# A change to a kernel

A Trainium2 kernel in Tile. Each change is traced through the code before it is run; then its result is given, and at the end why.

## The inputs

From the reference program:

~~~python
D_MODEL = 1024
BATCH = 1
SEQ = 2048
DEPTH = 2
N_A_LAYERS = DEPTH // 2
N_B_LAYERS = DEPTH - N_A_LAYERS
GLA_HEADS = 4
GLA_KEY_DIM = D_MODEL // 2
GLA_VAL_DIM = D_MODEL
GLA_HEAD_K = GLA_KEY_DIM // GLA_HEADS
GLA_HEAD_V = GLA_VAL_DIM // GLA_HEADS
GLA_GATE_RANK = 16
GLA_GATE_NORMALIZER = 16.0
GLA_CHUNK = 64
GLA_SPLITS = [GLA_KEY_DIM, 2 * GLA_KEY_DIM, 2 * GLA_KEY_DIM + GLA_VAL_DIM, 2 * GLA_KEY_DIM + 2 * GLA_VAL_DIM]
GLA_IN_DIM = 2 * GLA_KEY_DIM + 2 * GLA_VAL_DIM + GLA_GATE_RANK
SB_HEADS = 16
SB_HEAD_DIM = D_MODEL // SB_HEADS
SB_WIDTH = SB_HEADS * SB_HEAD_DIM
SB_QBLOCK = 128
RMS_EPS = 1e-6
kernel_name = 'yoco_gla_stickbreaking_adaln'
_first_inputs = setup_inputs
_narrow_inputs = setup_inputs
~~~

The reference program's inputs, by name, type and shape:

~~~text
x: float32 [1, 2048, 1024]
c: float32 [1, 1024]
norm_gain: float32 [2, 1024]
w_ada: float32 [2, 1024, 3072]
b_ada: float32 [2, 3072]
gla_w_in: float32 [1, 1024, 3088]
gla_w_gk2: float32 [1, 16, 512]
gla_b_gk: float32 [1, 512]
gla_o_gain: float32 [1, 256]
gla_w_out: float32 [1, 1024, 1024]
kv_gain: float32 [1024]
kv_w_ada: float32 [1024, 2048]
kv_b_ada: float32 [2048]
w_kv: float32 [1024, 2048]
sb_w_in: float32 [1, 1024, 2048]
sb_w_out: float32 [1, 1024, 1024]
final_gain: float32 [1024]
~~~

## The kernel

This version passes the check below. Lines that stand in the diff are not repeated here, as marked.

~~~python
from contextlib import ExitStack
import numpy as np
import concourse.bass as bass
import concourse.tile as tile
from concourse import mybir
from concourse._compat import with_exitstack
F32 = mybir.dt.float32
F32R = mybir.dt.float32r
AF = mybir.ActivationFunctionType
ALU = mybir.AluOpType
PSUM = bass.MemoryType.PSUM
DRAM = bass.MemoryType.DRAM
P = 128
D = 1024
KT = D // P
SEQ = 2048
TG = 512
NG = SEQ // TG
GH = 4
GV = 256
SBP = 8
EPS = 1e-6
GN = 16.0
QS = 128.0 ** -0.5
SCALE_B = 64.0 ** -0.5
@with_exitstack
# ... lines 27 to 41 stand in the diff
    def t4(name, shape, dt=F32):
        return m4.tile(shape, dt, tag="m4", name=name)
    def tact(name):
# ... lines 45 to 50 stand in the diff
                            fill=0.0, base=0, channel_multiplier=1)
    mean_d = cpool.tile([P, P], F32, tag="mean_d", name="mean_d")
    nc.vector.memset(mean_d, 1.0 / D)
    mean_v = cpool.tile([P, P], F32, tag="mean_v", name="mean_v")
    nc.vector.memset(mean_v, 1.0 / GV)
    ones = cpool.tile([P, 1], F32, tag="ones", name="ones")
    nc.vector.memset(ones, 1.0)
    epsc = cpool.tile([P, 1], F32, tag="epsc", name="epsc")
    nc.vector.memset(epsc, EPS)
    def vec(name, n):
        t = cpool.tile([P, n], F32, tag=name, name=f"v_{name}")
        nc.sync.dma_start(t, I[name])
        return t
    c_col = vec("c", KT)
    s_col = cpool.tile([P, KT], F32, tag="s_col", name="s_col")
    nc.scalar.activation(s_col, c_col, AF.Sigmoid)
    nc.vector.tensor_tensor(s_col, s_col, c_col, op=ALU.mult)
    b_ada = vec("b_ada", 48)
    norm_gain = vec("norm_gain", 16)
    kv_b_ada = vec("kv_b_ada", 16)
    kv_gain = vec("kv_gain", KT)
# ... lines 72 to 112 stand in the diff
        r = t2(f"r_{name}")
        q = t2(f"rq_{name}")
        nc.scalar.activation(r, ms, AF.Ln, bias=epsc)
        nc.scalar.activation(r, r, AF.Exp, scale=-0.5)
        nc.scalar.activation(q, r, AF.Square)
        nc.vector.scalar_tensor_tensor(q, ms, epsc, q, op0=ALU.add, op1=ALU.mult)
        nc.vector.tensor_scalar(q, q, -0.5, 1.5, op0=ALU.mult, op1=ALU.add)
        nc.vector.tensor_tensor(r, r, q, op=ALU.mult)
        return r
    def sumsq(name, xs):
        acc = t2(f"ss_{name}")
        for i, x in enumerate(xs):
            if i == 0:
                nc.scalar.activation(acc, x, AF.Square)
            else:
                s = t2(f"sq_{name}_{i}")
                nc.scalar.activation(s, x, AF.Square)
                nc.vector.tensor_tensor(acc, acc, s, op=ALU.add)
        return acc
    def split(dst, src):
        nc.scalar.activation(dst[:, 0], src, AF.Copy)
# ... lines 134 to 139 stand in the diff
                raw = wraw.tile([P, D], F32, tag="wraw", name=f"wa_{name}_{j}_{kt}")
                nc.sync.dma_start(raw, w[kt * P:(kt + 1) * P, (j0 + j) * D:(j0 + j + 1) * D])
                s = s_col[:, kt:kt + 1]
                if kt == 0:
# ... lines 144 to 155 stand in the diff
        return a, cond[:, 0:8]
# ... lines 157 to 163 stand in the diff
            t = t4(f"x_{g}_{i}", [P, 2, TG])
# ... lines 165 to 176 stand in the diff
            xn = t2(f"xn_{g}_{kt}")
            nc.vector.tensor_tensor(xn, xs[kt], r, op=ALU.mult)
            nc.scalar.activation(xn, xn, AF.Identity, bias=b[:, kt:kt + 1], scale=a[:, kt:kt + 1])
            split(h, xn)
            hs.append(h)
        return hs
    masks = t4("masks", [P, 2, TG])
    nc.gpsimd.memset(masks, 1.0)
    nc.gpsimd.memset(masks[:, 0].rearrange("p (c t) -> p c t", t=64)[:, :, 0:1], 0.0)
    nc.gpsimd.memset(masks[:, 1].rearrange("p (c t) -> p c t", t=128)[:, :, 0:1], 0.0)
    state = t4("state", [P, GH, GV])
    nc.gpsimd.memset(state, 0.0)
    lrw = cpool.tile([P, KT, 32], F32R, tag="lrw", name="lrw")
    gk2 = cpool.tile([32, 512], F32, tag="gk2", name="gk2")
    def gate_weights():
        raw = m2.tile([P, KT, 16], F32, tag="m2", name="lrw_raw")
        nc.sync.dma_start(raw, I["w_lr"])
        nc.scalar.activation(lrw[:, :, 0:16], raw, AF.Copy)
# ... lines 195 to 387 stand in the diff
        nc.vector.scalar_tensor_tensor(L.k[B, 0], pk[A], bk[A], L.k[A, 0].bitcast(F32),
# ... lines 389 to 405 stand in the diff
        L.v = t4(f"v2_{n}", [P, 4, 2, 2, 64], F32R)
# ... lines 407 to 499 stand in the diff
        for f in range(KT):
# ... lines 501 to 515 stand in the diff
def _blocks(w, n):
    w = np.asarray(w)
    return np.ascontiguousarray(w.reshape(KT, P, w.shape[1] // n, n).transpose(2, 1, 0, 3))
def _pair(a, b, n=P):
    return np.ascontiguousarray(np.concatenate([_blocks(a, n), _blocks(b, n)], axis=3))
def layout(inp):
    inp = {k: np.asarray(v) for k, v in inp.items()}
    wi = inp["gla_w_in"][0]
    kd = 512
    return {
        "x": np.ascontiguousarray(inp["x"][0].reshape(NG, TG, KT, P).transpose(0, 3, 2, 1)),
        "c": _col(inp["c"]),
        "b_ada": _col(inp["b_ada"]),
        "norm_gain": _col(inp["norm_gain"]),
        "kv_b_ada": _col(inp["kv_b_ada"]),
        "kv_gain": _col(inp["kv_gain"]),
        "final_gain": _col(inp["final_gain"]),
        "b_gk": _col(inp["gla_b_gk"]),
        "o_gain": _col(inp["gla_o_gain"]),
        "w_ada": inp["w_ada"],
        "kv_w_ada": inp["kv_w_ada"],
        "w_kq": _pair(wi[:, kd:2 * kd], wi[:, 0:kd]),
        "w_v": _blocks(wi[:, 2 * kd:2 * kd + D], 256),
        "w_g": _blocks(wi[:, 2 * kd + D:2 * kd + 2 * D], 256),
        "w_lr": _blocks(wi[:, 2 * kd + 2 * D:], 16)[0],
        "w_gk2": inp["gla_w_gk2"][0],
        "w_out0": _blocks(inp["gla_w_out"][0], 256),
        "w_kv": _pair(inp["w_kv"][:, :D], inp["w_kv"][:, D:]),
        "w_qg": _pair(inp["sb_w_in"][0][:, :D], inp["sb_w_in"][0][:, D:]),
        "w_out1": _blocks(inp["sb_w_out"][0], 256),
    }
def kernel(**inputs):
    import concourse.bacc as _bacc
    from concourse.bass_utils import run_bass_kernel_spmd as _run
    nc = _bacc.Bacc("TRN2", target_bir_lowering=False, num_devices=1)
    arrays, I = {}, {}
    for name, a in layout(inputs).items():
        arrays[f"in_{name}_dram"] = a = np.ascontiguousarray(a)
        I[name] = nc.dram_tensor(f"in_{name}_dram", a.shape, mybir.dt.from_np(a.dtype), kind="ExternalInput").ap()
    O = {"y": nc.dram_tensor("out_y_dram", (NG, P, KT, TG), F32, kind="ExternalOutput").ap()}
    with tile.TileContext(nc) as tc:
        yoco_kernel(tc, I, O)
    r = _run(nc, [arrays], core_ids=[0])
    y = r.results[0]["out_y_dram"]
    return np.ascontiguousarray(y.transpose(0, 3, 2, 1).reshape(1, SEQ, D))
~~~

## The check

Each version is built for the chip and then run in the instruction-level simulator with its race detector on. The run must end, and the outputs must be finite and agree with the reference within bounds. A version can fail by a data race, a semaphore race, a deadlock, NaN or inf, wrong values, a read of memory that it has not written, or a refusal by the build. The simulator fills memory that was never written with NaN and refuses most reads of bytes that still belong to an earlier tile. Tile gives a tile its slot at its first write; tiles of one tag take their slots in the order in which the code first writes them, while other ready work may be reordered; a deadlock over slots is found when the kernel is built. The race detector takes semaphore waits and drains, with what follows from them, as order. Queue order serves between TensorE's matmuls and transposes, except in the row-tile case below; on another engine it does not order a compute instruction's write after an earlier compute instruction's read, whatever the distance. It also counts as data races, when nothing orders them, two engines on one PSUM bank and 32-partition quadrant, reads included; two matmuls from different row tiles of one tiling mode into one bank and quadrant; and two Pool instructions in which different Q7 cores both read or both write the same 16 partitions, the cores being counted from each operand's start partition. A wait on an engine's compute instruction covers its earlier compute instructions. Most reads of SBUF or PSUM bytes last written under another tensor's name are refused, padding included.

## Change 1, to the kernel above

~~~diff
--- before.py
+++ after.py
@@ -27,15 +27,15 @@
 def yoco_kernel(ctx: ExitStack, tc: tile.TileContext, I: dict, O: dict):
     nc = tc.nc
     cpool = ctx.enter_context(tc.tile_pool(name="cpool", bufs=1))
-    act = ctx.enter_context(tc.tile_pool(name="act", bufs=14))
+    act = ctx.enter_context(tc.tile_pool(name="act", bufs=16))
     wraw = ctx.enter_context(tc.tile_pool(name="wraw", bufs=3))
     wsp = ctx.enter_context(tc.tile_pool(name="wsp", bufs=10))
     m4 = ctx.enter_context(tc.tile_pool(name="m4", bufs=12))
-    m2 = ctx.enter_context(tc.tile_pool(name="m2", bufs=20))
+    m2 = ctx.enter_context(tc.tile_pool(name="m2", bufs=18))
     pl = ctx.enter_context(tc.tile_pool(name="pl", bufs=2, space=PSUM))
-    pz = ctx.enter_context(tc.tile_pool(name="pz", bufs=3, space=PSUM))
+    pz = ctx.enter_context(tc.tile_pool(name="pz", bufs=2, space=PSUM))
     pw = ctx.enter_context(tc.tile_pool(name="pw", bufs=2, space=PSUM))
-    po = ctx.enter_context(tc.tile_pool(name="po", bufs=1, space=PSUM))
+    po = ctx.enter_context(tc.tile_pool(name="po", bufs=2, space=PSUM))
     dram = ctx.enter_context(tc.tile_pool(name="dram", bufs=1, space=DRAM))
     def t2(name, dt=F32):
         return m2.tile([P, TG], dt, tag="m2", name=name)
@@ -45,6 +45,7 @@
         return act.tile([P, 2, TG], F32R, tag="act", name=name)
     def bank(pool, name):
         return pool.tile([P, 512], F32, tag=pool.name, name=name)
+    ctx.enter_context(tc.manual_schedule(engines={mybir.EngineType.PE}))
     ident = cpool.tile([P, P], F32, tag="ident", name="ident")
     nc.gpsimd.memset(ident, 1.0)
     nc.gpsimd.affine_select(ident, ident, pattern=[[-1, P]], compare_op=ALU.is_equal,
@@ -72,41 +73,56 @@
     final_gain = vec("final_gain", KT)
     b_gk = vec("b_gk", GH)
     o_gain = vec("o_gain", 2)
-    def load_w(name, src, scale=None, bias_acc=None):
+    mods = {}
+    def load_half(name, src, hf):
+        raw = wraw.tile([P, 4, 256], F32, tag="wraw", name=f"wr_{name}_{hf}")
+        nc.sync.dma_start(raw, src[:, 4 * hf:4 * hf + 4, :])
+        hi = wsp.tile([P, 4, 256], F32R, tag="wsp", name=f"wh_{name}_{hf}")
+        lo = wsp.tile([P, 4, 256], F32R, tag="wsp", name=f"wl_{name}_{hf}")
+        return raw, hi, lo
+    def load_split(name, src):
         out = []
         for hf in range(2):
-            raw = wraw.tile([P, 4, 256], F32, tag="wraw", name=f"wr_{name}_{hf}")
-            nc.sync.dma_start(raw, src[:, 4 * hf:4 * hf + 4, :])
-            hi = wsp.tile([P, 4, 256], F32R, tag="wsp", name=f"wh_{name}_{hf}")
-            lo = wsp.tile([P, 4, 256], F32R, tag="wsp", name=f"wl_{name}_{hf}")
-            if scale is None:
-                nc.scalar.activation(hi, raw, AF.Copy)
-                nc.vector.tensor_tensor(lo, raw, hi.bitcast(F32), op=ALU.subtract)
-            else:
-                acc, shift = bias_acc
-                for j in range(4):
-                    kt = 4 * hf + j
-                    s = scale[:, kt:kt + 1]
-                    nc.scalar.activation(hi[:, j], raw[:, j], AF.Copy, scale=s)
-                    nc.vector.scalar_tensor_tensor(lo[:, j], raw[:, j], s, hi[:, j].bitcast(F32),
-                                                   op0=ALU.mult, op1=ALU.subtract)
-                    b = shift[:, kt:kt + 1]
-                    if kt == 0:
-                        nc.vector.tensor_scalar(acc, raw[:, j], b, None, op0=ALU.mult)
-                    else:
-                        nc.vector.scalar_tensor_tensor(acc, raw[:, j], b, acc,
-                                                       op0=ALU.mult, op1=ALU.add)
+            raw, hi, lo = load_half(name, src, hf)
+            nc.scalar.activation(hi, raw, AF.Copy)
+            nc.vector.tensor_tensor(lo, raw, hi.bitcast(F32), op=ALU.subtract)
+            out += [(hi[:, j], lo[:, j]) for j in range(4)]
+        return out
+    def load_scaled(name, src, out, mod, acc):
+        a, b = mod
+        for hf in range(2):
+            raw, hi, lo = load_half(name, src, hf)
+            out += [(hi[:, j], lo[:, j]) for j in range(4)]
             for j in range(4):
-                out.append((hi[:, j], lo[:, j]))
-        return out
-    def mm3(out, w, blk, x, n=KT):
-        for kt in range(n):
+                kt = 4 * hf + j
+                s = a[:, kt:kt + 1]
+                nc.scalar.activation(hi[:, j], raw[:, j], AF.Copy, scale=s)
+                nc.vector.scalar_tensor_tensor(lo[:, j], raw[:, j], s, hi[:, j].bitcast(F32),
+                                               op0=ALU.mult, op1=ALU.subtract)
+                s = b[:, kt:kt + 1]
+                if kt == 0:
+                    nc.vector.tensor_scalar(acc, raw[:, j], s, None, op0=ALU.mult)
+                else:
+                    nc.vector.scalar_tensor_tensor(acc, raw[:, j], s, acc, op0=ALU.mult, op1=ALU.add)
+                yield
+    def mm3(out, w, blk, x, order=range(KT), first=True, last=True):
+        end = len(order) - 1
+        for i, kt in enumerate(order):
             hi, lo = w[kt]
             hi = hi[:, blk * P:(blk + 1) * P]
             lo = lo[:, blk * P:(blk + 1) * P]
-            nc.tensor.matmul(out, hi, x[kt][:, 0], start=kt == 0, stop=False)
+            nc.tensor.matmul(out, hi, x[kt][:, 0], start=first and i == 0, stop=False)
             nc.tensor.matmul(out, hi, x[kt][:, 1], start=False, stop=False)
-            nc.tensor.matmul(out, lo, x[kt][:, 0], start=False, stop=kt == n - 1)
+            nc.tensor.matmul(out, lo, x[kt][:, 0], start=False, stop=last and i == end)
+            yield
+    def run(gen):
+        for _ in gen:
+            pass
+    def alongside(main, side, every=1):
+        for i, _ in enumerate(main):
+            if i % every == every - 1:
+                next(side, None)
+        run(side)
     def rstd(name, sq, mean):
         ms = bank(po, f"ms_{name}")
         nc.tensor.matmul(ms, mean, sq, start=True, stop=True)
@@ -134,6 +150,7 @@
         nc.vector.tensor_tensor(dst[:, 1], src, dst[:, 0].bitcast(F32), op=ALU.subtract)
     def ada(name, w, b, j0, n):
         cond = cpool.tile([P, 8 * n], F32, tag=f"cond_{name}", name=f"cond_{name}")
+        mods[name] = cond
         for j in range(n):
             acc = t4(f"aa_{name}_{j}", [P, D])
             for kt in range(KT):
@@ -144,12 +161,13 @@
                     nc.vector.tensor_scalar(acc, raw, s, None, op0=ALU.mult)
                 else:
                     nc.vector.scalar_tensor_tensor(acc, raw, s, acc, op0=ALU.mult, op1=ALU.add)
+                yield
             pc = bank(pl, f"pc_{name}_{j}")
             for f in range(8):
                 nc.tensor.matmul(pc[:, f:f + 1], acc[:, f * P:(f + 1) * P], ones, start=True, stop=True)
             nc.vector.tensor_tensor(cond[:, 8 * j:8 * j + 8], pc[:, 0:8],
                                     b[:, 8 * (j0 + j):8 * (j0 + j) + 8], op=ALU.add)
-        return cond
+            yield
     def modulation(name, gain, cond):
         a = cpool.tile([P, KT], F32, tag=f"a_{name}", name=f"a_{name}")
         nc.vector.scalar_tensor_tensor(a, cond[:, 8:16], 1.0, gain, op0=ALU.add, op1=ALU.mult)
@@ -157,7 +175,6 @@
     x1_d = [dram.tile([P, KT, TG], F32, tag=f"x1_{g}", name=f"x1_{g}") for g in range(NG)]
     xn_d = [dram.tile([P, KT, 2, TG], F32, tag=f"xn_{g}", name=f"xn_{g}") for g in range(NG)]
     og_d = [dram.tile([P, SBP, TG], F32, tag=f"og_{g}", name=f"og_{g}") for g in range(NG)]
-    mods = {}
     def load_x(g):
         xs = []
         for i in range(4):
@@ -165,12 +182,8 @@
             nc.sync.dma_start(t, I["x"][g][:, 2 * i:2 * i + 2, :])
             xs += [t[:, 0], t[:, 1]]
         return xs
-    def normed(g, xs):
-        r = rstd(f"x{g}", sumsq(f"x{g}", xs), mean_d)
-        if g == 0:
-            cond = ada("l0", I["w_ada"][0], b_ada, 0, 2)
-            mods["l0"] = modulation("l0", norm_gain[:, 0:8], cond)
-        a, b = mods["l0"]
+    def modulated(g, xs, r):
+        a, b = mods["l0m"]
         hs = []
         for kt in range(KT):
             h = tact(f"h_{g}_{kt}")
@@ -195,193 +208,273 @@
         nc.vector.tensor_tensor(lrw[:, :, 16:32], raw, lrw[:, :, 0:16].bitcast(F32), op=ALU.subtract)
         nc.sync.dma_start(gk2[0:16], I["w_gk2"])
         nc.sync.dma_start(gk2[16:32], I["w_gk2"])
-    def gla_gate(g, hs):
-        pr = bank(pl, f"plr_{g}")
+    def gate_low_rank(T):
+        pr = bank(po, f"plr_{T.g}")
         for kt in range(KT):
-            nc.tensor.matmul(pr[0:32], lrw[:, kt], hs[kt][:, 0], start=kt == 0, stop=False)
-            nc.tensor.matmul(pr[0:32], lrw[:, kt], hs[kt][:, 1], start=False, stop=kt == KT - 1)
-        lr = t2(f"lr_{g}")
-        nc.vector.tensor_copy(lr[0:32], pr[0:32])
-        return lr
-    def gla_head(g, h, hs, lr):
-        u = bank(pz, f"u_{g}_{h}")
-        nc.tensor.matmul(u, gk2[:, h * P:(h + 1) * P], lr[0:32], start=True, stop=True)
+            nc.tensor.matmul(pr[0:32], lrw[:, kt], T.hs[kt][:, 0], start=kt == 0, stop=False)
+            nc.tensor.matmul(pr[0:32], lrw[:, kt], T.hs[kt][:, 1], start=False, stop=kt == KT - 1)
+        T.lr = t2(f"lr_{T.g}")
+        nc.vector.tensor_copy(T.lr[0:32], pr[0:32])
+    def gate(T, h):
+        n = f"{T.g}_{h}"
+        u = bank(po, f"u_{n}")
+        nc.tensor.matmul(u, gk2[:, h * P:(h + 1) * P], T.lr[0:32], start=True, stop=True)
         bg = b_gk[:, h:h + 1]
-        gk = t2(f"gk_{g}_{h}")
-        e = t2(f"e_{g}_{h}")
+        gk = t2(f"gk_{n}")
+        e = t2(f"e_{n}")
         nc.vector.tensor_scalar(gk, u, bg, 0.0, op0=ALU.add, op1=ALU.min)
         nc.scalar.activation(e, u, AF.Abs, bias=bg)
         nc.scalar.activation(e, e, AF.Exp, scale=-1.0)
         nc.scalar.activation(e, e, AF.Ln, bias=1.0)
         nc.vector.tensor_tensor(gk, gk, e, op=ALU.subtract)
         b64 = e
-        b128 = t2(f"b128_{g}_{h}")
+        b128 = t2(f"b128_{n}")
         nc.vector.tensor_tensor_scan(b64, masks[:, 0], gk, 0.0, ALU.mult, ALU.add)
         nc.vector.tensor_tensor_scan(b128, masks[:, 1], gk, 0.0, ALU.mult, ALU.add)
         b64c = b64.rearrange("p (c t) -> p c t", t=64)
         b128c = b128.rearrange("p (c t) -> p c t", t=128)
-        wkq = load_w(f"kq{g}_{h}", I["w_kq"][h])
-        wv = load_w(f"v{g}_{h}", I["w_v"][h])
-        pk = bank(pl, f"pk_{g}_{h}")
-        mm3(pk, wkq, 0, hs)
-        bl = m2.tile([P, 8], F32, tag="bl", name=f"bl_{g}_{h}", bufs=2)
+        bl = m2.tile([P, 8], F32, tag="bl", name=f"bl_{n}", bufs=2)
         nc.vector.tensor_scalar(bl[:, 0:4], b128c[:, :, 127], 1.0 / GN, None, op0=ALU.mult)
         nc.vector.tensor_scalar(bl[:, 4:8], b64c[:, 0::2, 63], 1.0 / GN, None, op0=ALU.mult)
-        ke = gk
-        nc.scalar.activation(ke, b64, AF.Exp, scale=-1.0 / GN)
-        kf = t2(f"kf_{g}_{h}")
-        kn = t2(f"kn_{g}_{h}")
+        G = Piece()
+        G.ke, G.kf, G.kn, G.qe, G.qf = gk, t2(f"kf_{n}"), t2(f"kn_{n}"), b64, b128
+        nc.scalar.activation(G.ke, b64, AF.Exp, scale=-1.0 / GN)
         for s in range(4):
-            nc.scalar.activation(kf[:, s * P:(s + 1) * P], b128[:, s * P:(s + 1) * P], AF.Exp,
+            nc.scalar.activation(G.kf[:, s * P:(s + 1) * P], b128[:, s * P:(s + 1) * P], AF.Exp,
                                  bias=bl[:, s:s + 1], scale=-1.0 / GN)
-            nc.scalar.activation(kn[:, s * 64:(s + 1) * 64], b64c[:, 2 * s, :], AF.Exp,
+            nc.scalar.activation(G.kn[:, s * 64:(s + 1) * 64], b64c[:, 2 * s, :], AF.Exp,
                                  bias=bl[:, 4 + s:5 + s], scale=-1.0 / GN)
-        qe = b64
-        qf = b128
-        nc.scalar.activation(qe, b64, AF.Exp, scale=1.0 / GN)
-        nc.scalar.activation(qf, b128, AF.Exp, scale=1.0 / GN)
-        dec = m2.tile([P, 4], F32, tag="dec", name=f"dec_{g}_{h}", bufs=2)
-        nc.scalar.activation(dec, bl[:, 0:4], AF.Exp)
-        nc.vector.tensor_tensor(ke, pk, ke, op=ALU.mult)
-        nc.vector.tensor_tensor(kf, pk, kf, op=ALU.mult)
-        nc.vector.tensor_tensor(kn[:, 0:256].rearrange("p (c t) -> p c t", t=64),
-                                pk.rearrange("p (c t) -> p c t", t=64)[:, 0::2, :],
-                                kn[:, 0:256].rearrange("p (c t) -> p c t", t=64), op=ALU.mult)
-        pq = bank(pl, f"pq_{g}_{h}")
-        mm3(pq, wkq, 1, hs)
-        nc.vector.scalar_tensor_tensor(qe, pq, QS, qe, op0=ALU.mult, op1=ALU.mult)
-        nc.vector.scalar_tensor_tensor(qf, pq, QS, qf, op0=ALU.mult, op1=ALU.mult)
-        v = t4(f"v_{g}_{h}", [P, 4, GV])
+        nc.scalar.activation(G.qe, b64, AF.Exp, scale=1.0 / GN)
+        nc.scalar.activation(G.qf, b128, AF.Exp, scale=1.0 / GN)
+        G.dec = m2.tile([P, 4], F32, tag="dec", name=f"dec_{n}", bufs=3)
+        nc.scalar.activation(G.dec, bl[:, 0:4], AF.Exp)
+        T.G[h] = G
+    def qkv(T, h):
+        n = f"{T.g}_{h}"
+        G = T.G[h]
+        wv = load_split(f"v{n}", I["w_v"][h])
+        wkq = load_split(f"kq{n}", I["w_kq"][h])
+        G.v = t4(f"v_{n}", [P, 4, GV])
         for half in range(2):
-            pv = bank(pl, f"pv_{g}_{h}_{half}")
+            pv = bank(pl, f"pv_{n}_{half}")
             for s in range(2):
                 tb = 2 * half + s
                 o = pv[:, s * GV:(s + 1) * GV]
                 for kt in range(KT):
                     hi, lo = wv[kt]
-                    xh = hs[kt][:, 0, tb * P:(tb + 1) * P]
-                    xl = hs[kt][:, 1, tb * P:(tb + 1) * P]
+                    xh = T.hs[kt][:, 0, tb * P:(tb + 1) * P]
+                    xl = T.hs[kt][:, 1, tb * P:(tb + 1) * P]
                     nc.tensor.matmul(o, xh, hi, start=kt == 0, stop=False)
                     nc.tensor.matmul(o, xh, lo, start=False, stop=False)
                     nc.tensor.matmul(o, xl, hi, start=False, stop=kt == KT - 1)
-            nc.scalar.activation(v[:, 2 * half:2 * half + 2], pv, AF.Copy)
-        psc = bank(pw, f"psc_{g}_{h}")
+                    if kt % 2:
+                        yield
+            nc.scalar.activation(G.v[:, 2 * half:2 * half + 2], pv, AF.Copy)
+        pk = bank(pl, f"pk_{n}")
+        yield from mm3(pk, wkq, 0, T.hs)
+        nc.vector.tensor_tensor(G.ke, pk, G.ke, op=ALU.mult)
+        kn = G.kn[:, 0:256].rearrange("p (c t) -> p c t", t=64)
+        nc.vector.tensor_tensor(kn, pk.rearrange("p (c t) -> p c t", t=64)[:, 0::2, :], kn, op=ALU.mult)
+        nc.vector.tensor_tensor(G.kf, pk, G.kf, op=ALU.mult)
+        pq = bank(pl, f"pq_{n}")
+        yield from mm3(pq, wkq, 1, T.hs)
+        nc.vector.scalar_tensor_tensor(G.qe, pq, QS, G.qe, op0=ALU.mult, op1=ALU.mult)
+        nc.vector.scalar_tensor_tensor(G.qf, pq, QS, G.qf, op0=ALU.mult, op1=ALU.mult)
+    def gla(T, h):
+        n = f"{T.g}_{h}"
+        G = T.G.pop(h)
+        psc = bank(pw, f"psc_{n}")
         for s in range(4):
             c0 = s * P
-            nc.tensor.matmul(psc[:, c0:c0 + P], ke[:, c0:c0 + P], qe[:, c0:c0 + P], start=True, stop=True)
-            nc.tensor.matmul(psc[0:64, c0 + 64:c0 + P], kn[:, s * 64:(s + 1) * 64],
-                             qe[:, c0 + 64:c0 + P], start=True, stop=True)
-        sc = t2(f"sc_{g}_{h}")
+            nc.tensor.matmul(psc[:, c0:c0 + P], G.ke[:, c0:c0 + P], G.qe[:, c0:c0 + P], start=True, stop=True)
+            nc.tensor.matmul(psc[0:64, c0 + 64:c0 + P], G.kn[:, s * 64:(s + 1) * 64],
+                             G.qe[:, c0 + 64:c0 + P], start=True, stop=True)
+            yield
+        sc = t2(f"sc_{n}")
         nc.scalar.activation(sc, psc, AF.Copy)
         sc3 = sc.rearrange("p (c t) -> p c t", t=P)
         nc.gpsimd.affine_select(sc3, sc3, pattern=[[0, 4], [1, P]], compare_op=ALU.is_ge,
                                 fill=0.0, base=0, channel_multiplier=-1)
-        pkt = bank(pw, f"pkt_{g}_{h}")
+        pkt = bank(pw, f"pkt_{n}")
         for s in range(4):
-            nc.tensor.transpose(pkt[:, s * P:(s + 1) * P], kf[:, s * P:(s + 1) * P], ident)
-        kt_ = t2(f"kft_{g}_{h}")
-        nc.vector.tensor_copy(kt_, pkt)
-        pos = [bank(pz, f"po_{g}_{h}_{v2}") for v2 in range(2)]
+            nc.tensor.transpose(pkt[:, s * P:(s + 1) * P], G.kf[:, s * P:(s + 1) * P], ident)
+        kft = t2(f"kft_{n}")
+        nc.vector.tensor_copy(kft, pkt)
+        yield
+        yield
+        yield
+        pos = [bank(pz, f"po_{n}_{v2}") for v2 in range(2)]
         st = state[:, h]
         for s in range(4):
             for v2 in range(2):
                 o = pos[v2][:, s * P:(s + 1) * P]
-                nc.tensor.matmul(o, v[:, s, v2 * P:(v2 + 1) * P], sc[:, s * P:(s + 1) * P],
+                nc.tensor.matmul(o, G.v[:, s, v2 * P:(v2 + 1) * P], sc[:, s * P:(s + 1) * P],
                                  start=True, stop=False)
-                nc.tensor.matmul(o, st[:, v2 * P:(v2 + 1) * P], qf[:, s * P:(s + 1) * P],
+                nc.tensor.matmul(o, st[:, v2 * P:(v2 + 1) * P], G.qf[:, s * P:(s + 1) * P],
                                  start=False, stop=True)
-            pst = bank(pw, f"pst_{g}_{h}_{s}")
-            nc.tensor.matmul(pst[:, 0:GV], kt_[:, s * P:(s + 1) * P], v[:, s], start=True, stop=True)
-            nc.vector.scalar_tensor_tensor(st, st, dec[:, s:s + 1], pst[:, 0:GV],
+            pst = bank(pw, f"pst_{n}_{s}")
+            nc.tensor.matmul(pst[:, 0:GV], kft[:, s * P:(s + 1) * P], G.v[:, s], start=True, stop=True)
+            nc.vector.scalar_tensor_tensor(st, st, G.dec[:, s:s + 1], pst[:, 0:GV],
                                            op0=ALU.mult, op1=ALU.add)
-        r = rstd(f"o{g}_{h}", sumsq(f"o{g}_{h}", pos), mean_v)
-        on = t4(f"on_{g}_{h}", [P, 2, TG])
+            yield
+            yield
+        ss = sumsq(f"o{n}", pos)
+        yield
+        yield
+        yield
+        yield
+        r = rstd(f"o{n}", ss, mean_v)
+        on = t4(f"on_{n}", [P, 2, TG])
         for v2 in range(2):
             nc.vector.scalar_tensor_tensor(on[:, v2], pos[v2], o_gain[:, v2:v2 + 1], r,
                                            op0=ALU.mult, op1=ALU.mult)
-        return on
-    def gla_out_gate(g, h, hs, on):
-        wg = load_w(f"g{g}_{h}", I["w_g"][h])
-        ogs = []
+        T.on[h] = on
+        yield
+    def out_gate(T, h):
+        n = f"{T.g}_{h}"
+        wg = load_split(f"g{n}", I["w_g"][h])
         for v2 in range(2):
-            pg = bank(pl, f"pg_{g}_{h}_{v2}")
-            mm3(pg, wg, v2, hs)
-            sg = t2(f"sg_{g}_{h}_{v2}")
+            pg = bank(pl, f"pg_{n}_{v2}")
+            yield from mm3(pg, wg, v2, T.hs)
+            sg = t2(f"sg_{n}_{v2}")
             nc.scalar.activation(sg, pg, AF.Sigmoid)
             nc.vector.tensor_tensor(sg, pg, sg, op=ALU.mult)
+            T.sg[h, v2] = sg
+    def gated(T, h):
+        on = T.on.pop(h)
+        for v2 in range(2):
+            sg = T.sg.pop((h, v2))
             nc.vector.tensor_tensor(sg, on[:, v2], sg, op=ALU.mult)
-            og = tact(f"og_{g}_{h}_{v2}")
+            og = tact(f"og_{T.g}_{h}_{v2}")
             split(og, sg)
-            ogs.append(og)
-        return ogs
-    def gla_out(g, ogs):
-        if g == 0:
-            mods["g0"] = ada("g0", I["w_ada"][0], b_ada, 2, 1)
-        gate = mods["g0"]
-        x1s = []
+            T.og.append(og)
+    def out_proj(T):
+        g = T.g
+        gt = mods["g0"]
+        T.x1 = []
         for fp in range(4):
-            w = load_w(f"o{g}_{fp}", I["w_out0"][fp])
+            w = load_split(f"o{g}_{fp}", I["w_out0"][fp])
             x1 = t4(f"x1_{g}_{fp}", [P, 2, TG])
             nc.sync.dma_start(x1, I["x"][g][:, 2 * fp:2 * fp + 2, :])
             for j in range(2):
                 f = 2 * fp + j
                 py = bank(pl, f"py_{g}_{f}")
-                mm3(py, w, j, ogs)
-                nc.vector.scalar_tensor_tensor(x1[:, j], py, gate[:, f:f + 1], x1[:, j],
+                yield from mm3(py, w, j, T.og)
+                nc.vector.scalar_tensor_tensor(x1[:, j], py, gt[:, f:f + 1], x1[:, j],
                                                op0=ALU.mult, op1=ALU.add)
-                x1s.append(x1[:, j])
+                T.x1.append(x1[:, j])
             nc.sync.dma_start(x1_d[g][:, 2 * fp:2 * fp + 2, :], x1)
-        r = rstd(f"y{g}", sumsq(f"y{g}", x1s), mean_d)
+    def normed_out(T):
+        g = T.g
+        ss = sumsq(f"y{g}", T.x1)
+        for _ in range(16):
+            yield
+        r = rstd(f"y{g}", ss, mean_d)
         for f in range(KT):
-            nc.vector.tensor_tensor(x1s[f], x1s[f], r, op=ALU.mult)
+            nc.vector.tensor_tensor(T.x1[f], T.x1[f], r, op=ALU.mult)
             xn = tact(f"x1n_{g}_{f}")
-            split(xn, x1s[f])
+            split(xn, T.x1[f])
             nc.sync.dma_start(xn_d[g][:, f], xn.bitcast(F32))
-    def layer0():
-        hs = normed(0, load_x(0))
-        gate_weights()
-        for g in range(NG):
-            lr = gla_gate(g, hs)
-            ons = [gla_head(g, h, hs, lr) for h in range(GH)]
-            ogs = []
-            for h in range(GH):
-                ogs += gla_out_gate(g, h, hs, ons[h])
-            gla_out(g, ogs)
-            if g == 1:
-                cond = ada("kv", I["kv_w_ada"], kv_b_ada, 0, 2)
-                mods["kv"] = modulation("kv", kv_gain, cond)
-            if g == 2:
-                cond = ada("l1", I["w_ada"][1], b_ada[:, 24:48], 0, 3)
-                mods["l1"] = modulation("l1", norm_gain[:, 8:16], cond)
-                mods["g1"] = cond[:, 16:24]
-            if g + 1 < NG:
-                hs = normed(g + 1, load_x(g + 1))
+            yield
     class Piece:
         pass
-    def pair_weights(p):
+    def start_group(g):
+        T = Piece()
+        T.g, T.G, T.on, T.sg, T.og = g, {}, {}, {}, []
+        T.x = load_x(g)
+        T.ss = sumsq(f"x{g}", T.x)
+        return T
+    def chain(*gens):
+        for x in gens:
+            yield from x
+    def call(f, *a):
+        f(*a)
+        yield
+    def layer0():
+        T = start_group(0)
+        r = rstd("x0", T.ss, mean_d)
+        gate_weights()
+        run(ada("l0", I["w_ada"][0], b_ada, 0, 2))
+        mods["l0m"] = modulation("l0", norm_gain[:, 0:8], mods["l0"])
+        T.hs = modulated(0, T.x, r)
+        after = iter(())
+        slow = chain(ada("g0", I["w_ada"][0], b_ada, 2, 1))
+        for g in range(NG):
+            gate_low_rank(T)
+            gate(T, 0)
+            alongside(qkv(T, 0), chain(after, call(gate, T, 1)), 1)
+            for h in range(1, GH):
+                side = chain(gla(T, h - 1), call(gate, T, h + 1) if h + 1 < GH else ())
+                alongside(qkv(T, h), side, 1)
+                alongside(out_gate(T, h - 1), slow if g else chain(slow), 1 if g else 1)
+                gated(T, h - 1)
+            side = gla(T, GH - 1)
+            if g + 1 < NG:
+                N = start_group(g + 1)
+            alongside(out_gate(T, GH - 1), side, 1)
+            gated(T, GH - 1)
+            if g + 1 < NG:
+                r = rstd(f"x{g + 1}", N.ss, mean_d)
+                N.hs = modulated(g + 1, N.x, r)
+            run(out_proj(T))
+            after = normed_out(T)
+            if g == 0:
+                slow = ada("kv", I["kv_w_ada"], kv_b_ada, 0, 2)
+            if g == 1:
+                mods["kvm"] = modulation("kv", kv_gain, mods["kv"])
+                slow = ada("l1", I["w_ada"][1], b_ada[:, 24:48], 0, 3)
+            if g == 2:
+                mods["l1m"] = modulation("l1", norm_gain[:, 8:16], mods["l1"])
+                mods["g1"] = mods["l1"][:, 16:24]
+                slow = iter(())
+            if g + 1 < NG:
+                T = N
+        run(after)
+    A, B = slice(0, 64), slice(64, 128)
+    def new_weights(p):
         W = Piece()
-        accs = [m2.tile([P, 256], F32, tag="wacc", name=f"wacc_{p}_{i}", bufs=2) for i in range(2)]
-        W.kv = load_w(f"kv{p}", I["w_kv"][p], mods["kv"][0], (accs[0], mods["kv"][1]))
-        W.qg = load_w(f"qg{p}", I["w_qg"][p], mods["l1"][0], (accs[1], mods["l1"][1]))
+        W.acc = t2(f"wacc_{p}").rearrange("p (i f) -> p i f", i=2)
+        W.w, W.bias = {}, None
+        return W
+    def pair_weights(p, W, i):
+        which, m = (("w_kv", "kvm"), ("w_qg", "l1m"))[i]
+        W.w[which] = []
+        return load_scaled(f"{which}{p}", I[which][p], W.w[which], mods[m], W.acc[:, i])
+    def pair_bias(p, W):
         pb = bank(pl, f"pb_{p}")
         W.bias = m2.tile([P, 4], F32, tag="wbias", name=f"wbias_{p}", bufs=2)
         for i in range(4):
-            nc.tensor.matmul(pb[:, i:i + 1], accs[i // 2][:, (i % 2) * P:(i % 2 + 1) * P], ones,
+            nc.tensor.matmul(pb[:, i:i + 1], W.acc[:, i // 2, (i % 2) * P:(i % 2 + 1) * P], ones,
                              start=True, stop=True)
         nc.vector.tensor_copy(W.bias, pb[:, 0:4])
-        return W
-    def pair_linear(p, g, W, prev):
+    LIN_STEPS = 4 * KT + 1
+    def pair_linear(p, g, W, Ls):
         L = Piece()
+        prev = Ls[g - 1] if g else None
+        Ls.append(L)
         xs = []
         for kt in range(KT):
             x = tact(f"xb_{p}_{g}_{kt}")
             nc.sync.dma_start(x.bitcast(F32), xn_d[g][:, kt])
             xs.append(x)
         n = f"{p}_{g}"
+        pv = bank(pl, f"lv_{n}")
+        yield from mm3(pv, W.w["w_kv"], 1, xs)
+        if W.bias is None:
+            pair_bias(p, W)
         bk, bv, bq, bgt = [W.bias[:, i:i + 1] for i in range(4)]
-        A, B = slice(0, 64), slice(64, 128)
+        vt = t2(f"vt_{n}")
+        nc.scalar.activation(vt, pv, AF.Identity, bias=bv)
+        L.last = m2.tile([P, 1], F32, tag="vlast", name=f"vl_{n}", bufs=2)
+        nc.gpsimd.tensor_copy(L.last, vt[:, TG - 1:TG])
+        dv = t2(f"dv_{n}")
+        nc.vector.tensor_tensor(dv[:, 1:], vt[:, 1:], vt[:, 0:TG - 1], op=ALU.subtract)
+        if prev is None:
+            nc.gpsimd.tensor_copy(dv[:, 0:1], vt[:, 0:1])
+        else:
+            nc.gpsimd.tensor_tensor(dv[:, 0:1], vt[:, 0:1], prev.last, op=ALU.subtract)
         pk = bank(pl, f"lk_{n}")
-        mm3(pk, W.kv, 0, xs)
+        yield from mm3(pk, W.w["w_kv"], 0, xs)
         L.k = t4(f"k_{n}", [P, 2, TG], F32R)
         nc.scalar.activation(L.k[A, 0], pk[A], AF.Identity, bias=bk[A])
         nc.scalar.activation(L.k[B, 1], pk[B], AF.Identity, bias=bk[B])
@@ -389,17 +482,18 @@
                                        op0=ALU.add, op1=ALU.subtract)
         nc.vector.scalar_tensor_tensor(L.k[A, 1], pk[B], bk[B], L.k[B, 1].bitcast(F32),
                                        op0=ALU.add, op1=ALU.subtract)
-        pv = bank(pl, f"lv_{n}")
-        mm3(pv, W.kv, 1, xs)
-        vt = m2.tile([P, TG + 1], F32, tag="vt", name=f"vt_{n}", bufs=2)
-        nc.scalar.activation(vt[:, 1:], pv, AF.Identity, bias=bv)
-        if prev is None:
-            nc.gpsimd.memset(vt[:, 0:1], 0.0)
-        else:
-            nc.gpsimd.tensor_copy(vt[:, 0:1], prev.vt[:, TG:TG + 1])
-        L.vt = vt
-        dv = t2(f"dv_{n}")
-        nc.vector.tensor_tensor(dv, vt[:, 1:], vt[:, 0:TG], op=ALU.subtract)
+        pq = bank(pl, f"lq_{n}")
+        yield from mm3(pq, W.w["w_qg"], 0, xs)
+        L.q = t4(f"q_{n}", [P, 2, TG], F32R)
+        L.ql = t2(f"ql_{n}", F32R)
+        nc.scalar.activation(L.q[A, 0], pq[A], AF.Identity, bias=bq[A])
+        nc.scalar.activation(L.q[B, 1], pq[B], AF.Identity, bias=bq[B])
+        nc.gpsimd.dma_start(L.q[B, 0].bitcast(F32), L.q[A, 0].bitcast(F32))
+        nc.gpsimd.dma_start(L.q[A, 1].bitcast(F32), L.q[B, 1].bitcast(F32))
+        nc.vector.scalar_tensor_tensor(L.ql[A], pq[A], bq[A], L.q[A, 0].bitcast(F32),
+                                       op0=ALU.add, op1=ALU.subtract)
+        nc.vector.scalar_tensor_tensor(L.ql[B], pq[B], bq[B], L.q[B, 1].bitcast(F32),
+                                       op0=ALU.add, op1=ALU.subtract)
         pd = bank(pl, f"pd_{n}")
         for s in range(4):
             nc.tensor.transpose(pd[:, s * P:(s + 1) * P], dv[:, s * P:(s + 1) * P], ident)
@@ -407,93 +501,97 @@
         pd4 = pd.rearrange("p (s h d) -> p s h d", s=4, h=2)
         nc.scalar.activation(L.v[:, :, :, 0], pd4, AF.Copy)
         nc.vector.tensor_tensor(L.v[:, :, :, 1], pd4, L.v[:, :, :, 0].bitcast(F32), op=ALU.subtract)
-        pq = bank(pl, f"lq_{n}")
-        mm3(pq, W.qg, 0, xs)
-        L.q = t4(f"q_{n}", [P, 2, TG], F32R)
-        L.ql = t2(f"ql_{n}", F32R)
-        nc.scalar.activation(L.q[A, 0], pq[A], AF.Identity, bias=bq[A])
-        nc.scalar.activation(L.q[B, 1], pq[B], AF.Identity, bias=bq[B])
-        nc.scalar.activation(L.q[B, 0], pq[A], AF.Identity, bias=bq[A])
-        nc.scalar.activation(L.q[A, 1], pq[B], AF.Identity, bias=bq[B])
-        nc.vector.scalar_tensor_tensor(L.ql[A], pq[A], bq[A], L.q[A, 0].bitcast(F32),
-                                       op0=ALU.add, op1=ALU.subtract)
-        nc.vector.scalar_tensor_tensor(L.ql[B], pq[B], bq[B], L.q[B, 1].bitcast(F32),
-                                       op0=ALU.add, op1=ALU.subtract)
+        yield
         pg = bank(pl, f"lg_{n}")
-        mm3(pg, W.qg, 1, xs)
+        yield from mm3(pg, W.w["w_qg"], 1, xs)
         L.g = t2(f"g_{n}")
         nc.scalar.activation(L.g, pg, AF.Sigmoid, bias=bgt)
         nc.vector.scalar_tensor_tensor(L.g, pg, bgt, L.g, op0=ALU.add, op1=ALU.mult)
-        return L
-    def attention(p, g, Ls):
-        L = Ls[g]
-        og = t2(f"oB_{p}_{g}")
-        for h in range(2):
+    class Unit:
+        def __init__(self, p, g, h, c, Ls, before):
+            self.p, self.g, self.h, self.c = p, g, h, c
+            self.Ls, self.before = Ls, before
+            self.diag = c == g
+            self.n = f"{p}_{g}_{h}_{c}"
+            self.S, self.split = [], []
+        def scores(self, tb):
+            L, h, diag = self.Ls[self.g], self.h, self.diag
+            k = self.Ls[self.c].k
+            mine = slice(64 * h, 64 * h + 64)
+            w = (tb + 1) * P if diag else TG
+            tcol = slice(tb * P, (tb + 1) * P)
+            z = bank(pz, f"z_{self.n}_{tb}")[:, 0:w]
+            nc.tensor.matmul(z, L.q[:, h, tcol], k[:, h, 0:w], start=True, stop=False)
+            nc.tensor.matmul(z, L.ql[mine, tcol], k[mine, h, 0:w], start=False, stop=True)
+            s_ = t2(f"S_{self.n}_{tb}")
+            s = s_[:, 0:w]
+            nc.scalar.activation(s, z, AF.Sigmoid, scale=SCALE_B)
+            nc.scalar.activation(z, z, AF.Sigmoid, scale=-SCALE_B)
+            if diag:
+                nc.gpsimd.affine_select(s[:, w - P:], s[:, w - P:], pattern=[[-1, P]],
+                                        compare_op=ALU.is_gt, fill=0.0, base=0, channel_multiplier=1)
+            nc.vector.tensor_tensor_scan(s[:, ::-1], z[:, ::-1], s[:, ::-1],
+                                         0.0 if diag else self.before.S[tb][:, 0:1], ALU.mult, ALU.add)
+            self.S.append(s_)
+        def turn(self, sb):
+            t0 = sb if self.diag else 0
+            pt = bank(pw, f"pt_{self.n}_{sb}")
+            for tb in range(t0, 4):
+                nc.tensor.transpose(pt[:, tb * P:(tb + 1) * P], self.S[tb][:, sb * P:(sb + 1) * P], ident)
+            hi = t2(f"sh_{self.n}_{sb}", F32R)[:, t0 * P:]
+            lo = t2(f"sl_{self.n}_{sb}", F32R)[:, t0 * P:]
+            nc.scalar.activation(hi, pt[:, t0 * P:], AF.Copy)
+            nc.vector.tensor_tensor(lo, pt[:, t0 * P:], hi.bitcast(F32), op=ALU.subtract)
+            self.split.append((hi, lo))
+        def values(self, sb):
+            if self.diag and sb == 0:
+                self.o = bank(po, f"o_{self.n}")
+            elif sb == 0:
+                self.o = self.before.o
+            t0 = sb if self.diag else 0
+            o = self.o[:, t0 * P:]
+            v = self.Ls[self.c].v[:, sb, self.h].rearrange("p a d -> p (a d)")
+            hi, lo = self.split[sb]
+            nc.tensor.matmul(o, v, hi, start=self.diag and sb == 0, stop=False)
+            nc.tensor.matmul(o, v, lo, start=False, stop=self.c == 0 and sb == 3)
+            if self.c == 0 and sb == 3:
+                self.finish()
+        def finish(self):
+            p, g, h = self.p, self.g, self.h
+            L = self.Ls[g]
             mine = slice(64 * h, 64 * h + 64)
             other = slice(64 - 64 * h, 128 - 64 * h)
-            po_ = bank(po, f"o_{p}_{g}_{h}")
-            prev = None
-            for c in range(g, -1, -1):
-                n = f"{p}_{g}_{h}_{c}"
-                diag = c == g
-                S = []
-                for tb in range(4):
-                    w = (tb + 1) * P if diag else TG
-                    tcol = slice(tb * P, (tb + 1) * P)
-                    z = bank(pz, f"z_{n}_{tb}")
-                    nc.tensor.matmul(z[:, 0:w], L.q[:, h, tcol], Ls[c].k[:, h, 0:w], start=True, stop=False)
-                    nc.tensor.matmul(z[:, 0:w], L.ql[mine, tcol], Ls[c].k[mine, h, 0:w], start=False, stop=True)
-                    s = t2(f"S_{n}_{tb}")
-                    nc.scalar.activation(s[:, 0:w], z[:, 0:w], AF.Sigmoid, scale=SCALE_B)
-                    nc.scalar.activation(z[:, 0:w], z[:, 0:w], AF.Sigmoid, scale=-SCALE_B)
-                    if diag:
-                        nc.gpsimd.affine_select(s[:, w - P:w], s[:, w - P:w], pattern=[[-1, P]],
-                                                compare_op=ALU.is_gt, fill=0.0, base=0,
-                                                channel_multiplier=1)
-                    nc.vector.tensor_tensor_scan(s[:, 0:w][:, ::-1], z[:, 0:w][:, ::-1], s[:, 0:w][:, ::-1],
-                                                 0.0 if diag else prev[tb][:, 0:1], ALU.mult, ALU.add)
-                    S.append(s)
-                prev = S
-                for sb in range(4):
-                    t0 = sb if diag else 0
-                    w0 = t0 * P
-                    pt = bank(pw, f"pt_{n}_{sb}")
-                    for tb in range(t0, 4):
-                        nc.tensor.transpose(pt[:, tb * P:(tb + 1) * P], S[tb][:, sb * P:(sb + 1) * P], ident)
-                    hi = t2(f"sh_{n}_{sb}", F32R)
-                    lo = t2(f"sl_{n}_{sb}", F32R)
-                    nc.scalar.activation(hi[:, w0:], pt[:, w0:], AF.Copy)
-                    nc.vector.tensor_tensor(lo[:, w0:], pt[:, w0:], hi[:, w0:].bitcast(F32), op=ALU.subtract)
-                    vv = Ls[c].v[:, sb, h].rearrange("p a d -> p (a d)")
-                    first = diag and sb == 0
-                    last = c == 0 and sb == 3
-                    nc.tensor.matmul(po_[:, w0:], vv, hi[:, w0:], start=first, stop=False)
-                    nc.tensor.matmul(po_[:, w0:], vv, lo[:, w0:], start=False, stop=last)
+            if h == 0:
+                L.o = t2(f"oB_{p}_{g}")
             tmp = t2(f"ot_{p}_{g}_{h}")
-            nc.scalar.activation(tmp[mine], po_[other], AF.Copy)
-            nc.vector.tensor_tensor(og[mine], po_[mine], tmp[mine], op=ALU.add)
-        nc.vector.tensor_tensor(og, og, L.g, op=ALU.mult)
-        nc.sync.dma_start(og_d[g][:, p], og)
+            nc.scalar.activation(tmp[mine], self.o[other], AF.Copy)
+            nc.vector.tensor_tensor(L.o[mine], self.o[mine], tmp[mine], op=ALU.add)
+            if h == 1:
+                nc.vector.tensor_tensor(L.o, L.o, L.g, op=ALU.mult)
+                nc.sync.dma_start(og_d[g][:, p], L.o)
+    FINAL_STEPS = 64
     def final(g):
-        gate = mods["g1"]
+        gt = mods["g1"]
         ogs = []
-        for i in range(4):
-            raw = t4(f"ogr_{g}_{i}", [P, 2, TG])
-            nc.sync.dma_start(raw, og_d[g][:, 2 * i:2 * i + 2, :])
-            for j in range(2):
-                og = tact(f"ogs_{g}_{i}_{j}")
-                split(og, raw[:, j])
-                ogs.append(og)
+        for i in range(SBP):
+            raw = t2(f"ogr_{g}_{i}")
+            nc.sync.dma_start(raw, og_d[g][:, i, :])
+            og = tact(f"ogs_{g}_{i}")
+            split(og, raw)
+            ogs.append(og)
         x2s = []
         for fp in range(4):
-            w = load_w(f"f{g}_{fp}", I["w_out1"][fp])
-            x2 = t4(f"x2_{g}_{fp}", [P, 2, TG])
+            w = load_split(f"f{g}_{fp}", I["w_out1"][fp])
+            x2 = act.tile([P, 2, TG], F32, tag="act", name=f"x2_{g}_{fp}")
             nc.sync.dma_start(x2, x1_d[g][:, 2 * fp:2 * fp + 2, :])
+            pys = [bank(pl, f"pf_{g}_{2 * fp + j}") for j in range(2)]
+            for hf in range(2):
+                for j in range(2):
+                    yield from mm3(pys[j], w, j, ogs, range(4 * hf, 4 * hf + 4), hf == 0, hf == 1)
             for j in range(2):
                 f = 2 * fp + j
-                py = bank(pl, f"pf_{g}_{f}")
-                mm3(py, w, j, ogs)
-                nc.vector.scalar_tensor_tensor(x2[:, j], py, gate[:, f:f + 1], x2[:, j],
+                py = pys[j]
+                nc.vector.scalar_tensor_tensor(x2[:, j], py, gt[:, f:f + 1], x2[:, j],
                                                op0=ALU.mult, op1=ALU.add)
                 x2s.append(x2[:, j])
         r = rstd(f"f{g}", sumsq(f"f{g}", x2s), mean_d)
@@ -501,15 +599,66 @@
             nc.vector.scalar_tensor_tensor(x2s[f], x2s[f], final_gain[:, f:f + 1], r,
                                            op0=ALU.mult, op1=ALU.mult)
             nc.sync.dma_start(O["y"][g][:, f, :], x2s[f])
+    LAG_T, LAG_V = 4 + 1, 1
+    def layer1():
+        Ls = {p: [] for p in range(SBP)}
+        Ws = {0: new_weights(0)}
+        for i in range(2):
+            run(pair_weights(0, Ws[0], i))
+        run(pair_linear(0, 0, Ws[0], Ls[0]))
+        turns, values = [], []
+        def step(gens, at):
+            for f in gens:
+                gen, n, f0, f1 = f[:4]
+                want = min(n, int(n * (at - f0) / (f1 - f0) + 1e-6))
+                while f[4] < want:
+                    next(gen, None)
+                    f[4] += 1
+        for p in range(SBP):
+            for g in range(NG):
+                units = []
+                for h in range(2):
+                    before = None
+                    for c in range(g, -1, -1):
+                        before = Unit(p, g, h, c, Ls[p], before)
+                        units.append(before)
+                fill = []
+                if g + 1 < NG:
+                    fill.append([pair_linear(p, g + 1, Ws[p], Ls[p]), LIN_STEPS, 0, 1, 0])
+                elif p + 1 < SBP:
+                    fill.append([pair_weights(p + 1, Ws[p + 1], 1), KT, 0, 0.4, 0])
+                    fill.append([pair_linear(p + 1, 0, Ws[p + 1], Ls[p + 1]), LIN_STEPS, 0, 1, 0])
+                if g == 2 and p + 1 < SBP:
+                    Ws[p + 1] = new_weights(p + 1)
+                    fill.append([pair_weights(p + 1, Ws[p + 1], 0), KT, 0.5, 1, 0])
+                if p == SBP - 1 and g:
+                    fill.append([final(g - 1), FINAL_STEPS, 0, 1, 0])
+                steps = [(u, j) for u in units for j in range(4)]
+                for i, (u, j) in enumerate(steps):
+                    u.scores(j)
+                    turns.append((u, j))
+                    step(fill, (i + 0.5) / len(steps))
+                    if len(values) > LAG_V:
+                        v = values.pop(0)
+                        v[0].values(v[1])
+                    step(fill, (i + 1) / len(steps))
+                    if len(turns) > LAG_T:
+                        t = turns.pop(0)
+                        t[0].turn(t[1])
+                        values.append(t)
+                for f in fill:
+                    run(f[0])
+        while turns or values:
+            if turns:
+                t = turns.pop(0)
+                t[0].turn(t[1])
+                values.append(t)
+            if len(values) > (LAG_V if turns else 0):
+                v = values.pop(0)
+                v[0].values(v[1])
+        run(final(NG - 1))
     layer0()
-    for p in range(SBP):
-        W = pair_weights(p)
-        Ls = []
-        for g in range(NG):
-            Ls.append(pair_linear(p, g, W, Ls[-1] if Ls else None))
-            attention(p, g, Ls)
-            if p == SBP - 1:
-                final(g)
+    layer1()
 def _col(a):
     a = np.asarray(a).reshape(-1)
     return np.ascontiguousarray(a.reshape(-1, P).T)
~~~

### Trace

1. The diff, hunk by hunk.
 - Pools: `act` 14 to 16, `m2` 20 to 18, `pz` 3 to 2, `po` 1 to 2. `pl` and `pw` stay at 2.
 - `tc.manual_schedule(engines={mybir.EngineType.PE})` is added.
 - Weight loading becomes `load_split` (immediate) and `load_scaled` (generator, folds modulation, accumulates `acc`). `mm3` becomes a generator over `order`. `run` and `alongside` are added.
 - `ada` becomes a generator that fills `mods`.
 - Layer 0 is split into `gate`, `qkv`, `gla`, `out_gate`, `gated`, `out_proj` and `normed_out`. `dec` gets 3 slots.
 - Layer 1: `wacc` moves to tag `m2`, `vt` becomes a plain `m2` tile with `vlast`, and two halves of `L.q` are filled by Pool DMAs.
 - Attention becomes `Unit` with delayed `turn` and `values`.
 - `final` becomes a generator with two `pl` banks open per `fp`, and `x2` in tag `act`.
 - `layer1` interleaves fills with the units.

2. Is there space? PSUM is 2+2+2+2 = 8 banks, all of them. For SBUF, with tiles rounded up to 32 bytes: act 65536, wraw 12288, wsp 40960, m4 49152, m2 36864, together 204800. The printed `cpool` tiles come to about 5536 (gk2 2048, lrw 1024, three squares 1536, the rest columns), and `bl`, `dec`, `wbias`, `vlast` to 288. The total is 210624 against 212992 (the Trainium skill's SBUF page: about 208 KiB usable). It fits.

3. Is the Pool DMA into `L.q` legal? `L.q[B, 0].bitcast(F32)` from `L.q[A, 0].bitcast(F32)` has equal dtypes and separate partitions, and the source is written by the ScalarE line before it. The value equals the removed `nc.scalar.activation(L.q[B, 0], pq[A], ...)`. Closed by those writers.

4. Is `dv` complete? `dv[:, 1:]` comes from VectorE. Column 0 comes from Pool, either `vt[:, 0:1]` or `vt[:, 0:1]` minus `prev.last`. `vlast` has 2 slots; `last` of group g+1 takes the second while group g's is read. All SBUF, so Pool may read it. Closed.

5. Layer 0 dictionary keys: `mods["g0"]` is needed by `out_proj(T)` at g=0. `slow` is exhausted in the h=1 `alongside`, because that function ends with `run(side)`. `mods["kv"]` is filled during g=1 and `mods["l1"]` during g=2, each before its `modulation`. Closed. For h=3, `chain(..., ())` yields nothing more.

6. Unit indices: `before` is None only on the diagonal, where the scan starts from 0.0. `values` opens the bank with `start` at diagonal sb=0 over all 512 columns and stops at c=0, sb=3. For g=0 the one unit both opens and finishes. At most two `o` banks are needed. Closed.

7. `wsp` with 10 slots: a pair holds 8. The next pair's `w_kv` starts at fraction 0.5 of g=2, and the current `w_kv` is last used by `lk`, whose yields end at 16/33 = 0.485. The next `w_qg` starts at g=3, after `lg`. Closed.

8. When is the bias taken? At g=3, `pair_weights(..., 1)` has `KT, 0, 0.4` and `pair_linear(p + 1, 0, ...)` has 33 steps over 0 to 1. `pair_bias` runs in the 9th `next` of the linear, after 8 yields of `mm3`. With 32 steps, int(33·at) first reaches 9 at at = 9/32 = 0.28125. The weights generator then has int(8·0.28125/0.4) = int(5.625) = 5 steps done. So `W.acc[:, 1]` holds kt 0 to 4 when the matmul reads it, and `W.bias` is never rebuilt. For pairs 1 to 7, `bq` and `bgt` lack kt 5, 6, 7. This is a value fault wherever the shift is nonzero, if the kernel gets that far.

9. `final` beside `pair_linear`. At p=7, g=1 both branches append: `pair_linear(7, 2)` because g+1 < NG, and `final(0)` because `p == SBP - 1 and g`. Linear is first in the list. There are 16 steps, so `at` advances by 1/32.
 - at 1/32: linear 1 `next`, final 2.
 - at 2/32: linear 2, final 4.
 - at 3/32: linear 3, final 6.
 Linear's first `next` takes 8 `act` tiles (`xb`) and first writes bank `lv`. Final's first `next` takes 8 `act` tiles (`ogs`), then `x2_0_0`, and first writes `pf_0_0`. Its 5th `next`, the first with j=1, first writes `pf_0_1`.

10. Can `pf_0_1` get a bank? `pl` has 2 slots: `lv` has received only kt 0 to 2, and `pf_0_0` waits for its hf=1 half. If the manual schedule holds TensorE to code order, `lv`'s kt 3 to 7 sit behind the blocked matmul, and neither bank is freed. The body of `manual_schedule` is not printed, so the case where TensorE may be reordered needs testing too.

11. With reordering allowed, `lv` can finish, `vt` reads it, and `pf_0_1` takes its bank. `pl` is then held by `pf_0_0` and `pf_0_1`. The next tile of the tag, `lk` (9th linear `next`), comes after them in first-write order. The two are released by `scalar_tensor_tensor(x2[:, j], py, gt..., x2[:, j])`, which needs `x2_0_0`.

12. Can `x2_0_0` get an `act` slot? Its first write is the DMA from `x1_d`. All 16 slots are held: 8 `xb`, 8 `ogs`.
 - `ogs` are read by every `fp` up to 3, so they are still needed at `x2_0_0`'s first write.
 - Each `xb` is read by `lk`, `lq` and `lg`, and is released only after its `lg` matmul.
 - `lk` needs a `pl` bank, which needs the `x2_0_0` arithmetic.
 The cycle is x2 → xb → lk → pl bank → x2. No engine order breaks it. Tiles of earlier groups are no help: slots already returned by them are what the 16 occupy.

13. `wsp` in the same place: 2 free slots, and half 0 is used before half 1 by the `hf` loop. That part closes; it does not loosen step 12.

14. `m2` near its limit: at a unit's first score there can be 9 `S`, 4 split tiles, `ql`, `g`, next `ql` and `oB`, 17 in all. It is tight, but transposes free `S` without needing a new `m2` tile. It is not the deciding place.

15. Weighing: the slot cycle of steps 10 to 12 holds on every schedule and is met when the kernel is built, before any value is computed. The early bias of step 8 would give wrong values only in a kernel that builds. The forecast is a deadlock over the `pl` and `act` slots at p=7, g=1.

Verdict before the run: it deadlocks (chance of passing: 3 in 100).

### Result

The version deadlocked.

~~~text
DeadlockException: Deadlock detected!
Tile wh_f0_0_1_23308 (needed by I-23310, InstActivation from kernel.py::87) is waiting for a slot of tag 'wsp' of pool 'wsp' (bufs=10); all of that tag's slots are held by wh_f0_0_0_23302, wh_w_kv7_0_21877, wh_w_kv7_1_22044, wh_w_qg7_0_22212, wh_w_qg7_1_22361, wl_f0_0_0_23303, wl_w_kv7_0_21878, wl_w_kv7_1_22045, wl_w_qg7_0_22213, wl_w_qg7_1_22362.
Tile wr_f0_2_0_23641 (needed by I-23642, InstDMACopy from kernel.py::79) is waiting for a slot of tag 'wraw' of pool 'wraw' (bufs=3); all of that tag's slots are held by wr_f0_0_1_23306, wr_f0_1_0_23472, wr_f0_1_1_23478.
Tile x2_0_0_23312 (needed by I-23313, InstDMACopy from kernel.py::586) is waiting for a slot of tag 'act' of pool 'act' (bufs=16); all of that tag's slots are held by ogs_0_0_23262, ogs_0_1_23267, ogs_0_2_23272, ogs_0_3_23277, ogs_0_4_23282, ogs_0_5_23287, ogs_0_6_23292, ogs_0_7_23297, xb_7_2_0_23240, xb_7_2_1_23242, xb_7_2_2_23244, xb_7_2_3_23246, xb_7_2_4_23248, xb_7_2_5_23250, xb_7_2_6_23252, xb_7_2_7_23254.
Tile pf_0_1_23315 (needed by I-23350, InstMatmult from kernel.py::114) is waiting for a slot of tag 'pl' of pool 'pl' (bufs=2); all of that tag's slots are held by lv_7_2_23256, pf_0_0_23314.
If the tiles on a line above must be live at the same time, raise bufs= for their tag or give some of them another tag.
  line 705, in kernel: with tile.TileContext(nc) as tc:
~~~

## Trying a fix

Steps 9 to 12 found it: lv_7_2 and pf_0_0 hold both pl slots against pf_0_1, while eight xb_7_2 and eight ogs_0 tiles hold act's 16 against x2_0_0. Linear must finish, trailing reads included, before final starts. Step 8's early bias is mended too.

~~~diff
--- before.py
+++ after.py
@@ -625,7 +625,11 @@
                 fill = []
                 if g + 1 < NG:
-                    fill.append([pair_linear(p, g + 1, Ws[p], Ls[p]), LIN_STEPS, 0, 1, 0])
+                    lin = pair_linear(p, g + 1, Ws[p], Ls[p])
+                    if p == SBP - 1 and g:
+                        fill.append([lin, LIN_STEPS + 1, 0.2, 0.55, 0])
+                    else:
+                        fill.append([lin, LIN_STEPS, 0, 1, 0])
                 elif p + 1 < SBP:
-                    fill.append([pair_weights(p + 1, Ws[p + 1], 1), KT, 0, 0.4, 0])
+                    fill.append([pair_weights(p + 1, Ws[p + 1], 1), KT, 0, 0.25, 0])
                     fill.append([pair_linear(p + 1, 0, Ws[p + 1], Ls[p + 1]), LIN_STEPS, 0, 1, 0])
                 if g == 2 and p + 1 < SBP:
@@ -633,5 +637,5 @@
                     fill.append([pair_weights(p + 1, Ws[p + 1], 0), KT, 0.5, 1, 0])
                 if p == SBP - 1 and g:
-                    fill.append([final(g - 1), FINAL_STEPS, 0, 1, 0])
+                    fill.append([final(g - 1), FINAL_STEPS + 1, 0.55, 1, 0])
                 steps = [(u, j) for u in units for j in range(4)]
                 for i, (u, j) in enumerate(steps):
~~~

Linear ends by 0.55, so final meets free pl banks and at most 12 act tiles. Its first og_d read now follows the previous group's last finish, at step index 6; before, it preceded that write. Eight weight steps end at 0.25, before the bias at 0.28125. Risks: m2 reaches 17 of 18, and at g=1 final has two free wsp slots, enough only because half 0 is consumed first. An unseen value fault or race remains possible. Chance of passing: 77 in 100.

The patched version passed the check.

The pass confirms that the build and every run check succeed; it was not run on a chip. It tests no hunk alone, so that the early bias by itself fails the check stays unproven. The patch cures the fault and gives up `final`'s overlap before 0.55, at g=3 too, where no linear runs. "m2 reaches 17 of 18" is false for the kernel: at pair 7's g=0 the fifth score has 18 with `dv`. "Linear ends by 0.55" is not exact: its last calls (33 and 34 at g=1, 34 at g=2) come at 0.5625, where `final` also gets its first call, and linear goes first only because it stands first in `fill`. "must finish" is sufficient, not shown necessary.

## Why change 1 failed

A slot returns only after its tile's last use, so a wait is hopeless when every holder's last use either needs the waiting tile or stands behind the blocked instruction in an order that is kept. Here `lv_7_2` still needs kt 3 to 7, coded on TensorE behind the blocked first matmul of `pf_0_1`, and `pf_0_0` still needs weight half 1. The body of `manual_schedule` is not printed, but the message shows `lv_7_2` held although all its `xb` tiles had slots, which agrees with TensorE kept in code order. Weight slots belong to the same knot, which the tries' cause leaves out. Before the change, `pair_linear` and `attention` returned before `final(g)` was called, so in code order every linear bank and input so far had its last read before `final(g)`'s first write.

On a chip. The build stops while the instructions are being ordered, so no program exists and nothing reaches a chip.

The trace in hindsight. The forecast was right. Steps 9 and 10 decided it: their counts (3 and 6 calls, kt 0 to 2) recompute, and the message confirms both `pl` holders.

Step 13 is false for the failing version: "That part closes". `wsp` is 8 + 2 = 10 of 10, and `f0_0_0` stays until `pf_0_1` reads it, so `wh_f0_0_1` waits and `wsp` is in the cycle. Step 15's "`pl` and `act` slots" omits it. In the patched version pair 7 still holds eight at g=1 and the two slots suffice, because `pf_0_1` gets its bank.

Steps 11 and 12 assume reordering, which was not run; so does step 15's "on every schedule". Step 10 rested on an unprinted body.

Step 8's early bias recomputes (5 of 8 kt). Its wrong values were not run; in the patched version all eight steps precede it.

Step 9 misses a second fault in the same place. The first `next` of `final(0)` reads `og_d[0]` for all eight pairs, but with `LAG_T` 5 and `LAG_V` 1 the `finish` that writes pair 7's part is coded only at the seventh score of g=1. The build stopped first, so this was not run. In the patched version the start at 0.55 puts that read after the write at g=1, 2 and 3.

To carry over. When two generators are interleaved under a manual TensorE order, count, at the point where the second opens each bank, every pool that both hold (banks, weight halves, activations), and ask whether each holder's last reader is kept behind the blocked instruction or needs the tile that waits.
